# A change to a kernel

A Trainium2 kernel in raw Bass. Each change is traced through the code before it is run; then its result is given, and at the end why.

## The inputs

From the reference program:

~~~python
D_MODEL = 1024
BATCH = 1
SEQ = 256
DEPTH = 2
GRID_W = 64
CTX_LEN = 256
N_EVEN = (DEPTH + 1) // 2
N_ODD = DEPTH // 2
EPS = 1e-6
ROPE_BASE = 10000.0
BLOCK = 128
F_GROUPS = 4
F_GROUP_DIM = 128
F_WIDTH = F_GROUPS * F_GROUP_DIM
MLA_HEADS = 8
MLA_NOPE = 64
MLA_ROPE = 32
MLA_V = 64
MLA_Q_RANK = 384
MLA_KV_RANK = 256
MLA_WIDTH = MLA_HEADS * MLA_V
MLA_SCALE = 1.0 / math.sqrt(MLA_NOPE + MLA_ROPE)
EVEN_SPLITS = (F_WIDTH, F_WIDTH, MLA_Q_RANK, MLA_KV_RANK, MLA_ROPE, MLA_WIDTH)
EVEN_IN = sum(EVEN_SPLITS)
KV_COL0 = 2 * F_WIDTH + MLA_Q_RANK
KV_COL1 = KV_COL0 + MLA_KV_RANK + MLA_ROPE
EVEN_OUT = F_WIDTH + MLA_WIDTH
GQA_HEADS = 16
GQA_KV_HEADS = 4
GQA_GROUP = GQA_HEADS // GQA_KV_HEADS
GQA_HEAD_DIM = 64
WINDOW = 128
GQA_Q = GQA_HEADS * GQA_HEAD_DIM
GQA_KV = GQA_KV_HEADS * GQA_HEAD_DIM
GQA_WIDTH = GQA_Q
GQA_SCALE = 1.0 / math.sqrt(GQA_HEAD_DIM)
ODD_SPLITS = (GQA_Q, GQA_KV, GQA_KV, GQA_WIDTH)
ODD_IN = sum(ODD_SPLITS)
HEAD_DIM = 64
N_BRANCH = 4
def setup_inputs(seed=0):
    out = dict(first_inputs(seed))
    for name, value in second_inputs(seed + 1).items():
        if name != "x":
            out[name + "_2"] = value
    return out
def setup_inputs(seed=0):
    import zlib
    import numpy as np
    out = dict(_drawn_inputs(seed))
    spreads = {}
    factors = {'ctx': 3.235,
     'b_mod': 4.642,
     'norm_g': 8.0,
     'e_q_norm': 8.0,
     'e_w_qb': 4.067,
     'e_kv_norm': 8.0,
     'o_sink': 8.0,
     'b_ada_2': 3.238,
     'pool_scale_2': 24.47,
     'b_up_2': 8.0}
    for name, (base, spread) in spreads.items():
        noise = np.random.default_rng([zlib.crc32(name.encode()), seed]).standard_normal(out[name].shape)
        drawn = base * np.exp(spread * noise) if base else spread * noise
        out[name] = __import__('jax').numpy.asarray(drawn.astype(out[name].dtype))
    for name, factor in factors.items():
        out[name] = (out[name] * factor).astype(out[name].dtype)
    return out
~~~

## The kernel

This version passes the check below. Parts that the changes do not touch are left out, as marked.

~~~python
from contextlib import ExitStack
import concourse.bass as bass
from concourse import mybir
F32 = mybir.dt.float32
F32R = mybir.dt.float32r
I32 = mybir.dt.int32
ALU = mybir.AluOpType
ACT = mybir.ActivationFunctionType
AX_X = mybir.AxisListType.X
P = 128
D = 1024
KD = D // P
N = 256
TC = N // P
TALL = 2 * TC
COLS = 512
FW, QR, KVR, ROPE = 512, 384, 256, 32
# ... lines 18 to 23 stand in the diff
GATE0 = FORGET0 + FH
DFF = 4 * D
LAYERS = 2
# ... lines 27 to 30 left out
HEAD_SCALE = float(HD) ** -0.5
# ... lines 32 to 39 left out
K_ID, K_ONE, K_CAUSAL, K_WIN, K_ROPE = 0, 128, 256, 384, 512
# ... lines 41 to 60 left out
FIRST_MODS = [("shift0", 2, False), ("scale0", 2, False), ("shift1", 2, False),
# ... lines 62 to 66 left out
def mod_jobs(mods, c, group):
    _, streams, rows = mods[c]
    if not rows:
        return [(("mod", c), group)]
    return [(("mod", c, v, h), group) for v in range(streams) for h in range(2)]
def first_jobs():
    lo, hi, last = (0, 1, 2, 3), (4, 5, 6, 7), (7,)
    jobs = [(("vec",), last)] + [(("mod rows", c, h), lo) for c in range(PE_MODS) for h in range(2)]
    jobs += mod_jobs(FIRST_MODS, 0, (5,)) + mod_jobs(FIRST_MODS, 1, (6,))
    jobs += [(("xT", k), lo) for k in range(KD)]
    jobs += [(("fin", m), hi) for m in range(4)] + [(("fgate", m), lo) for m in range(4)]
    jobs += mod_jobs(FIRST_MODS, 2, lo)
    jobs += [(("qa", t), hi) for t in range(TALL)] + [(("kva", t), lo) for t in range(TALL)]
    jobs += mod_jobs(FIRST_MODS, 3, last)
# ... lines 81 to 85 left out
    jobs += [(("mgate", m), lo) for m in range(4)]
    jobs += [(("qaT", k), (4, 5)) for k in range(3)] + [(("kvaT", k), (4, 5)) for k in range(2)]
    jobs += [(("qb", h, t), lo) for h in range(2) for t in range(TALL)]
    jobs += [(("kvb", t, h), (6, 7)) for t in range(TALL) for h in range(2)]
    for h in range(MH):
        jobs += [(("qT", h), (0, 1)), (("kT", h), (2, 3))]
    for h in range(MH + 2):
        if h < MH:
            jobs += [(("S", h, i), (0, 1)) for i in range(3)]
        if 1 <= h <= MH:
# ... lines 96 to 98 left out
        if h == 3:
            jobs += mod_jobs(FIRST_MODS, 4, last)
    jobs += [(("eout", h, t), lo) for h in range(2) for t in range(TALL)]
    jobs += mod_jobs(FIRST_MODS, 5, last)
    jobs += [(("oxT", k), lo) for k in range(KD)]
# ... lines 104 to 120 stand in the diff
    jobs += [((s,), lo) for s in ("pin", "cb", "cc", "ch")] + [(("mqk", t), lo) for t in range(TC)]
    jobs += [((s,), lo) for s in ("mv", "fq", "fk", "fv", "forget")]
    jobs += [(("poolT", m), (4, 5)) for m in range(2)] + [(("mixT",), (6,))]
    jobs += [(("mqT",), (4,)), (("mkT",), (5,))]
    for a in range(10):
        if a < 8:
            jobs += [(("S", a), (4, 5))]
        if a in GATES_BESIDE:
            jobs += gate_jobs(GATES_BESIDE.index(a), lo)
# ... lines 130 to 133 left out
        if a in MODS_BESIDE:
            jobs += mod_jobs(LAYER_MODS, MODS_BESIDE.index(a), lo)
    jobs += gate_jobs(6, lo) + gate_jobs(7, lo)
    jobs += [(("o", h, t), lo) for h in range(2) for t in range(TC)]
    jobs += [(("x2T", i), hi) for i in range(4)] + mod_jobs(LAYER_MODS, 3, lo)
    for j in range(9):
        if j < 8:
            jobs += [(("up", j, i), lo) for i in range(2)]
        if j == 1:
            jobs += [(("down", t, h), (4 + 2 * t + h,)) for t in range(TC) for h in range(2)]
        if j in (6, 8):
            jobs += mod_jobs(LAYER_MODS, j // 2 + 1, lo)
# ... lines 146 to 151 left out
def place_jobs(jobs):
    turn, held, place = {}, [0] * 8, {}
    for name, group in jobs:
        n = turn.get(group, 0)
        turn[group] = n + 1
# ... lines 157 to 162 left out
LAYER_PLACE, LAYER_HELD = place_jobs(layer_jobs())
COUNTS = {
# ... lines 165 to 171 stand in the diff
    "high_ready": (len(FIRST_SPLIT), len(SPLIT_SLABS)), "u_ready": (KD, 12),
    "conv_ready": (0, 1), "merged": (0, 12), "norm1": (0, 1), "hdn_ready": (0, 8),
}
class Section:
    def __init__(self, layer=None):
        self.layer = layer
        self.place = FIRST_PLACE if layer is None else LAYER_PLACE
        self.mods = FIRST_MODS if layer is None else LAYER_MODS
# ... lines 180 to 194 left out
    def chunk(self, c, q):
        return q % 2, self.of(2 * len(FIRST_MODS), 2 * len(LAYER_MODS), 2 * c + q // 2)
# ... lines 197 to 211 left out
    def link(self, ins):
        self.n += 1
        ins.then_inc(self.sem, 1)
        self.eng.wait_ge(self.sem, self.sec.of(self.start, self.per, self.n))
# ... lines 216 to 218 left out
def program(nc, t, out):
    ctx = ExitStack()
    with ctx:
        def sb(name, shape, dt=F32, where=ctx):
            return where.enter_context(nc.sbuf_tensor(name, shape, dt))
# ... lines 224 to 234 left out
        mcol = sb("modulation_columns", [P, 2, 2 * KD])
# ... lines 236 to 239 left out
        nwt = sb("newton", [P, 4, TALL])
        nwi = sb("newton_bits", [P, 2, TALL], I32)
# ... lines 242 to 248 stand in the diff
        posf = sb("positions_float", [P, TC])
        ident = kst[:, K_ID:K_ID + P]
        ones = kst[:, K_ONE:K_ONE + P]
        causal = kst[:, K_CAUSAL:K_CAUSAL + P]
        window = kst[:, K_WIN:K_WIN + P]
# ... lines 254 to 260 left out
        ev = sb("even_v", [P, TALL, MH * NOPE], where=even)
# ... lines 262 to 271 left out
        qrow = A3[:, 0:TALL * MH * MHD].rearrange("p (t h n) -> p t h n", t=TALL, h=MH)
        krow = B3[:, 0:TALL * MH * MHD].rearrange("p (t h n) -> p t h n", t=TALL, h=MH)
# ... lines 274 to 280 left out
        qT_e = bigC[0:MHD, :].rearrange("p (h n) -> p h n", h=MH)
        kT_e = bigE[0:MHD, :].rearrange("p (h n) -> p h n", h=MH)
# ... lines 283 to 288 left out
        odd = ExitStack()
        xn_o = sb("odd_xn", [P, TALL, D], where=odd)
        hhigh_o = sb("odd_hT_high", [P, KD, 2 * N], F32R, where=odd)
        hlow_o = sb("odd_hT_low", [P, KD, 2 * N], F32R, where=odd)
        oq = sb("odd_q", [P, TC, D], where=odd)
        okr = sb("odd_k", [P, TALL, GKV, 2, HD], where=odd)
        ov = sb("odd_v", [P, TALL, GKV * HD], where=odd)
        oyT = sb("odd_yT", [P, KD, N], where=odd)
        orot = sb("odd_rotary_products", [P, 2, GH, HD // 2], where=odd)
        sink = sb("sinks", [P, 2, GH], where=odd)
        inputs = ExitStack()
        whigh_o = sb("odd_weights_high", [P, SSLOTS, WCOLS], F32R, where=inputs)
        wlow_o = sb("odd_weights_low", [P, SSLOTS, WCOLS], F32R, where=inputs)
# ... lines 302 to 313 stand in the diff
        hyb = ExitStack()
        xn = sb("xn", [P, TC, D], where=hyb)
# ... lines 316 to 331 left out
        vr = sb("v", [P, TC, 8, HD], where=hyb)
# ... lines 333 to 361 left out
        consts_in, vecs_in, x_in, sink_in, fing_in, kE_in, kH_in, pos_in = (sem(s) for s in (
# ... lines 363 to 365 left out
        S = {name: sem(name) for name in COUNTS}
# ... lines 367 to 449 left out
        def _(pool):
# ... lines 451 to 454 left out
            def mod_start(sec, c):
# ... lines 456 to 459 left out
                w, bias, c0 = mod_source(sec, c)
                for v in range(sec.mods[c][1] if sec.layer is not None or c >= PE_MODS else 0):
                    order.link(pool.memset(acc[v][:, b, :], 0.0))
                    take_wait(1)
                    pool.dma_start(acc[v][0:1, b, :], bias[c0:c0 + D].unsqueeze(0)).then_inc(acc_init[b], 16)
# ... lines 465 to 477 left out
                mod_chunks(sec, c)
            sec = Section()
# ... lines 480 to 485 stand in the diff
                order.section(sec, POOL_LINKS)
                def add_terms(j, i):
# ... lines 488 to 491 left out
                    pool.tensor_tensor(merged[:, m:m + 2, :], merged[:, m:m + 2, :],
                                       term[:, i, :].rearrange("p (m n) -> p m n", m=2), ALU.add
# ... lines 494 to 513 left out
        def _(pe):
            sec = Section()
            def start(job):
                b, before = sec.bank(job, 0)
                if sec.layer is not None or before > 0:
                    pe.wait_ge(free[b], before)
                return bank[b]
            owed, last = [], [None, True]
            def track(ins):
                if owed and not last[1]:
                    last[0].then_inc(owed.pop(0), 1)
                last[0], last[1] = ins, False
                return ins
            def product(*args, **kw):
                return track(pe.matmul(*args, **kw))
# ... lines 529 to 535 left out
            def done(ins, job):
                signal(ins, full[sec.bank(job, 0)[0]])
            def copied(job):
                b, n = sec.bank(job, 1)
                pe.wait_ge(free[b], n)
            def pay_owed(job):
                copied(job)
                o = bank[sec.bank(job, 0)[0]]
                while owed:
                    product(o[:, 0:1], ones, ones[:, 0:1], start=True, stop=True)
                    last[0].then_inc(owed.pop(0), 1)
# ... lines 547 to 573 left out
            def reduce_part(c):
                _, streams, rows = sec.mods[c]
                slot, before = sec.chunk(c, 3)
                pe.wait_ge(m_free[slot], before + 1)
                if rows:
                    for v in range(streams):
                        for h in range(2):
                            o = start(("mod", c, v, h))
                            ins = product(o[:, :], ones, acc[v][:, c % 2, COLS * h:COLS * h + COLS],
                                            start=True, stop=True)
                            done(ins, ("mod", c, v, h))
                else:
                    o = start(("mod", c))
                    for v in range(streams):
                        for k in range(KD):
                            ins = product(o[:, v * KD + k:v * KD + k + 1], acc[v][:, c % 2, P * k:P * k + P],
                                            ones[:, 0:1], start=True, stop=True)
                    done(ins, ("mod", c))
                signal(ins, S["acc_used"])
# ... lines 593 to 621 left out
            def turn(o, src, n, rows=P):
                return track(pe.transpose(o, src, ident[0:rows, 0:rows]))
            pe.wait_ge(consts_in, 16)
# ... lines 625 to 730 left out
            for h in range(MH + 2):
# ... lines 732 to 743 left out
                if 1 <= h <= MH:
                    a = h - 1
                    pe.wait_ge(S["p_ready"], a + 1)
# ... lines 747 to 753 left out
                if h >= 2:
                    a = h - 2
                    r = HD * (a % 2)
                    if a % 2 == 0:
                        pv = start(("PV", a // 2))
# ... lines 759 to 778 left out
            reduce_part(5)
# ... lines 780 to 792 left out
            for i in range(4):
                o = start(("oqT", i))
                for pr in range(2):
                    for tt in range(TC):
                        ins = turn(o[:, N * pr + P * tt:N * pr + P * tt + P],
                                   oq[:, tt, P * (2 * i + pr):P * (2 * i + pr) + P], P)
                done(ins, ("oqT", i))
# ... lines 800 to 802 left out
            for g in range(GKV):
                o = start(("okT", g))
# ... lines 805 to 854 stand in the diff
                u = lambda k: [uhigh[:, k, :], ulow[:, k, :]]
                ui = lambda k, i: [uhigh[:, k, P * i:P * i + P], ulow[:, k, P * i:P * i + P]]
# ... lines 857 to 861 left out
                def turn_xn(name, n0):
                    pe.wait_ge(S["xn_ready"], sec.at("xn_ready", n0))
                    for i in range(4):
                        o = start((name, i))
                        for j in range(2):
                            for tt in range(TC):
                                ins = turn(o[:, N * j + P * tt:N * j + P * tt + P],
                                           xn[:, tt, P * (2 * i + j):P * (2 * i + j) + P], P)
                        done(ins, (name, i))
                turn_xn("xT", TC)
                pe.wait_ge(lrow_in, l * (16 * 6) + 16 * 6)
                done(turn(start(("cols",))[:, 0:R_N], lrow[:, :], P, rows=R_N), ("cols",))
# ... lines 874 to 949 left out
                for a in range(10):
# ... lines 951 to 973 left out
                    if 1 <= a <= 8:
                        b = a - 1
                        pe.wait_ge(S["p_ready"], sec.at("p_ready", b + 1))
# ... lines 977 to 980 left out
                    if a >= 2:
                        b = a - 2
                        r = HD * (b % 2)
                        if b % 2 == 0:
                            pv = start(("PV", b // 2))
# ... lines 986 to 1001 left out
                for j in range(9):
# ... lines 1003 to 1009 left out
                    if j >= 1:
                        d = j - 1
                        pe.wait_ge(S["hdn_ready"], sec.at("hdn_ready", d + 1))
                        for s in range(2):
                            w = slab(f"down{d}", s)
                            for i in range(TC):
                                for h in range(2):
# ... lines 1017 to 1021 left out
                                    if d == 7 and s == 1:
                                        done(ins, ("down", i, h))
                            used(ins, f"down{d}", s)
                    if j == 6:
                        reduce_part(4)
                pay_owed(("mod", 5))
        @block.scalar
        def _(act):
# ... lines 1030 to 1032 left out
            def ready(job):
                b, n = sec.bank(job, 1)
                act.wait_ge(full[b], n)
                return bank[b]
            def release(ins, job):
# ... lines 1038 to 1043 stand in the diff
                b, n = sec.bank(job, 1)
                act.wait_ge(free[b], n)
            def high(*names):
                for name in names:
                    for h in range(2):
# ... lines 1049 to 1055 left out
                        act.activation(ring[:, s, 0:kn * cols], wring[:, slot, 0:kn * cols], ACT.Copy
# ... lines 1057 to 1059 left out
            def modulate(name, dst, parts):
                for c in parts:
                    copied(("mod", c))
                for k in range(KD):
# ... lines 1064 to 1066 left out
                    for v in range(2):
                        ins = act.activation(dst(k)[:, N * v:N * v + N], o[:, N * v:N * v + N], ACT.Identity,
                                             bias=mcol[:, 0, v * KD + k:v * KD + k + 1],
                                             scale=mcol[:, 1, v * KD + k:v * KD + k + 1])
                    release(ins, (name, k))
# ... lines 1072 to 1083 left out
            def copy_out(job, dst, src, scale=1.0):
                release(act.activation(dst, src, ACT.Copy, scale=scale), job)
# ... lines 1086 to 1121 left out
            for h in range(MH + 2):
                if h < MH:
                    b = h % 2
                    for i in range(TALL):
                        act.wait_ge(S["max_ready"], 3 * h + min(i, 2) + 1)
# ... lines 1127 to 1130 left out
                        ins = act.activation(prob_e[:, b, c0:c0 + n], src, ACT.Exp, bias=negmax[:, b, i:i + 1],
                                             accum_out=esum[:, b, i:i + 1])
                        if i != 2:
                            release(ins, job)
                if 1 <= h <= MH:
                    a = h - 1
                    for i in range(2):
                        o = ready(("PT", a, i))
                        copy_out(("PT", a, i), probT_e[:, a % 2, i, :], o[:, :])
# ... lines 1140 to 1142 left out
            act.dma_start(sink[:, 0, :], t["o_sink"].partition_broadcast(P) if False else
                          t["o_sink"].broadcast_to([P, GH])).then_inc(sink_in, 16)
# ... lines 1145 to 1149 left out
            for i in range(TALL):
                o = ready(("okv", i))
                if i < TC:
                    act.activation(ov[:, i, :], o[:, GKV * HD:2 * GKV * HD], ACT.Copy).then_inc(S["okv_act"], 1)
                else:
                    act.activation(ov[:, i, :], o[:, GKV * HD:2 * GKV * HD], ACT.Copy)
                    k = o[:, 0:GKV * HD].rearrange("p (g n) -> p g n", g=GKV)
                    for dup in range(2):
                        ins = act.activation(okr[:, i, :, dup, :], k, ACT.Copy)
                    release(ins, ("okv", i))
            high("og1")
            for m in range(4):
                tanh_tile(("og", m), ("og", m - 2) if m >= 2 else None, otanh[:, m % 2, :])
# ... lines 1163 to 1183 stand in the diff
            act.activation(rotary[:, 4, :], rotary[:, 3, :], ACT.Sin).then_inc(S["rotary_ready"], 1)
            with act.Fori(0, LAYERS) as l:
# ... lines 1186 to 1208 left out
                for g in range(4):
                    r = HD * (g % 2)
                    act.dma_start(wpool[r:r + HD, g // 2, r:r + HD],
# ... lines 1212 to 1214 left out
                def modulate_u(name, cols):
                    for i in range(4):
                        o = ready((name, i))
                        for j in range(2):
                            k = 2 * i + j
                            ins = act.activation(whole[:, k, :], o[:, N * j:N * j + N], ACT.Identity,
                                                 bias=cols[:, 0, k:k + 1], scale=cols[:, 1, k:k + 1])
# ... lines 1222 to 1225 left out
                def add_columns(job, dst, row):
                    o = ready(job)
                    for m in range(2):
                        ins = act.activation(dst[:, m, :], o[:, N * m:N * m + N], ACT.Identity,
                                             bias=lcol[:, row + m:row + m + 1])
# ... lines 1231 to 1245 left out
                act.activation(forget[:, 3, :], forget[:, 2, :], ACT.Ln, bias=1.0).then_inc(S["forget_act"], 1)
# ... lines 1247 to 1251 left out
                def gate_tanh(j):
                    for i in range(2):
# ... lines 1254 to 1256 left out
                        for m in range(2):
                            c = 4 * j + 2 * i + m
                            ins = act.activation(tanhg[:, i, N * m:N * m + N], o[:, N * m:N * m + N], ACT.Tanh,
                                                 bias=hcol[:, c:c + 1], scale=0.5)
                        release(ins, ("gate", j, i))
                for a in range(10):
                    if a < 8:
                        b = a % 2
                        o = ready(("S", a))
                        act.wait_ge(S["max_ready"], sec.at("max_ready", a + 1))
                        for i in range(TC):
                            c, n = P * i, P * (i + 1)
                            ins = act.activation(prob[:, b, c:c + n], o[:, c:c + n], ACT.Exp,
                                                 bias=negmax[:, b, i:i + 1], accum_out=esum[:, b, i:i + 1])
# ... lines 1271 to 1291 left out
                for j in range(8):
                    high(f"down{j - 1}" if j > 0 else "up1")
                    for i in range(2):
                        o = ready(("up", j, i))
                        for m in range(2):
                            c = R_UP + 4 * j + 2 * i + m
                            ins = act.activation(hdn[:, j % 2, 2 * i + m, :], o[:, N * m:N * m + N], ACT.Relu,
                                                 bias=lcol[:, c:c + 1])
# ... lines 1300 to 1304 left out
        def _(dve):
# ... lines 1306 to 1309 left out
            def ready(job):
                b, n = sec.bank(job, 1)
                dve.wait_ge(full[b], n)
                return bank[b]
            def release(ins, job):
                ins.then_inc(free[sec.bank(job, 0)[0]], 1)
            def copied(job):
                b, n = sec.bank(job, 1)
                dve.wait_ge(free[b], n)
            def gemv(c, q):
                b = c % 2
                _, streams, _ = sec.mods[c]
                slot, before = sec.chunk(c, q)
                dve.wait_ge(m_full[slot], before * 16 + 16)
                if q == 0:
                    dve.wait_ge(acc_init[b], sec.biases(c) * 16)
                first_block = sec.layer is None and c < 6
                w = mring[:, slot, :].rearrange("p (k n) -> p k n", k=4)
                for k in range(4):
                    for v in range(streams):
                        a = acc[v][:, b, COLS * (q // 2):COLS * (q // 2) + COLS]
                        col = (V_C + 8 * v if first_block else V_C2) + 4 * (q % 2) + k
                        ins = dve.scalar_tensor_tensor(out=a, in0=w[:, k, :], scalar=ccol[:, col:col + 1], in1=a,
                                                       op0=ALU.mult, op1=ALU.add)
                        if k == 3 and v == streams - 1:
                            ins.then_inc(m_free[slot], 1)
                            dve.wait_ge(m_free[slot], before + 1)
                        elif v == streams - 1:
                            link(ins)
# ... lines 1339 to 1374 left out
            def mod_columns(c, dst, scale, gains=None):
                _, streams, _ = sec.mods[c]
                o = ready(("mod", c))
                if sec.layer is None and c < PE_MODS:
                    cols = dst[:, scale, :]
                    bias = vcol[:, V_BM + KD * c:V_BM + KD * c + KD].unsqueeze(1).broadcast_to([P, 2, KD])
                    ins = dve.tensor_tensor(cols.rearrange("p (v k) -> p v k", v=2),
                                            o[:, 0:2 * KD].rearrange("p (k v) -> p v k", v=2), bias, ALU.add)
                    if scale:
                        link(ins)
                        for v in range(2):
                            d = dst[:, scale, KD * v:KD * v + KD]
                            ins = dve.scalar_tensor_tensor(out=d, in0=d, scalar=1.0, in1=gains, op0=ALU.add,
                                                           op1=ALU.mult)
                    release(ins, ("mod", c))
                    return
                for v in range(streams):
                    src, d = o[:, KD * v:KD * v + KD], dst[:, scale, KD * v:KD * v + KD]
                    if not scale:
                        ins = dve.tensor_copy(d, src)
                    elif gains is None:
                        ins = dve.tensor_scalar(d, src, 1.0, None, ALU.add)
                    else:
                        ins = dve.scalar_tensor_tensor(out=d, in0=src, scalar=1.0, in1=gains, op0=ALU.add,
                                                       op1=ALU.mult)
                release(ins, ("mod", c))
# ... lines 1401 to 1419 left out
            def maxima(src, h, i, signal=None):
                return dve.tensor_reduce(negmax[:, h % 2, i:i + 1], src, AX_X, ALU.max, negate=True)
            def normalise(blocks, h):
                for i, p in enumerate(blocks):
                    ins = dve.tensor_scalar(p, p, rsum[:, h % 2, i:i + 1], None, ALU.mult)
                ins.then_inc(S["p_ready"], 1)
# ... lines 1426 to 1432 left out
            def low(name, *parts):
                for h in parts or range(2):
# ... lines 1435 to 1438 left out
                    hi, lo = (whigh_o, wlow_o) if sec.layer is None else (whigh, wlow)
# ... lines 1440 to 1442 left out
            dve.wait_ge(consts_in, 16)
# ... lines 1444 to 1502 left out
            for i in range(TALL):
                ins = dve.tensor_copy(krow[:, i, :, NOPE:MHD], kpe[:, i, 0, :].unsqueeze(1).broadcast_to(
                    [P, MH, ROPE]))
            ins.then_inc(S["kpe_ready"], 1)
            gemv(4, 2)
            gemv(4, 3)
            for h in range(MH):
                o = ready(("kT", h))
                ins = dve.tensor_copy(kT_e[:, h, :], o[0:MHD, :])
                release(ins, ("kT", h))
            for h in range(MH + 2):
                if h < MH:
                    b = h % 2
                    for i in range(TC):
                        maxima(ready(("S", h, i))[:, :], h, i).then_inc(S["max_ready"], 1)
                    dve.tensor_reduce(negmax[:, b, 2:4], ready(("S", h, 2))[:, :].rearrange("p (i n) -> p i n", i=2),
                                      AX_X, ALU.max, negate=True).then_inc(S["max_ready"], 1)
                    if h >= 4:
                        gemv(5, h - 4)
                    copied(("S", h, 2))
                    link(dve.reciprocal(rsum[:, b, :], esum[:, b, :]))
                    normalise([prob_e[:, b, 0:COLS], prob_e[:, b, COLS:2 * COLS],
                               prob_e[:, b, 2 * COLS:2 * COLS + N], prob_e[:, b, 2 * COLS + N:3 * COLS]], h)
                if 1 <= h <= MH:
# ... lines 1527 to 1529 left out
                    release(ins, ("PT", a, 2))
                if h >= 3 and h % 2 == 1:
                    g = (h - 3) // 2
                    o = ready(("PV", g))
# ... lines 1534 to 1539 stand in the diff
                for i in range(TALL):
                    last = add_output(h, i, ("eout", h, i), grow_e[i // TC], etmp[:, i % 2, :], i)
            link(last)
# ... lines 1543 to 1552 left out
            link(dve.tensor_scalar(sink[:, 1, :], sink[:, 0, :], -1.0, None, ALU.mult))
            rot = [orot[:, s, :, :].rearrange("p h n -> p (h n)")[:, 0:8 * HD].rearrange(
                "p (h s n) -> p h s n", h=8, s=2) for s in range(2)]
            rotk = [r[:, 0:GKV] for r in rot]
            for h in range(2):
                low(("oq1", "okv")[h])
                for i in range(TC):
                    o = ready(("oq", h, i))[:, :].rearrange("p (h s n) -> p h s n", h=8, s=2)
                    ins = rotate(oq[:, i, COLS * h:COLS * h + COLS].rearrange("p (h s n) -> p h s n", h=8, s=2), o,
# ... lines 1562 to 1567 stand in the diff
                dve.wait_ge(S["okv_act"], i + 1)
                ins = rotate(okr[:, i, :, 0, :].rearrange("p g (s n) -> p g s n", s=2), o,
                             cos32[:, i, :], sin32[:, i, :], GKV, HD // 2, rotk, job=("okv", i))
# ... lines 1571 to 1574 left out
                gated_tile(("og", m), 8 + m, oyT[:, 2 * m:2 * m + 2, :].rearrange("p a n -> p (a n)"),
                           otanh[:, m % 2, :])
            for g in range(GKV):
# ... lines 1578 to 1616 stand in the diff
            y = rsqrt(TC, True)
            dve.wait_ge(fing_in, 16)
            for i in range(TC):
# ... lines 1620 to 1630 left out
            link(dve.tensor_scalar(rotary[:, 1, :], rotary[:, 0, :], 1.0 / (2.0 * 3.141592653589793), ROUND,
                                   ALU.mult, ALU.add))
            link(dve.tensor_scalar(rotary[:, 1, :], rotary[:, 1, :], ROUND, None, ALU.subtract))
            for part in (TWO_PI_1, TWO_PI_2, TWO_PI_3):
                src = 0 if part == TWO_PI_1 else 2
                link(dve.scalar_tensor_tensor(out=rotary[:, 2, :], in0=rotary[:, 1, :], scalar=-part,
                                              in1=rotary[:, src, :], op0=ALU.mult, op1=ALU.add))
# ... lines 1638 to 1640 left out
            dve.tensor_scalar(rotary[:, 3, :], rotary[:, 3, :], -1.0, 1.5707963267948966, ALU.mult, ALU.add
# ... lines 1642 to 1645 left out
            with dve.Fori(0, LAYERS) as l:
                sec = Section(l)
                order.section(sec, DVE_LINKS)
                def split_u(i):
                    src, hi, lo = (v[:, 2 * i:2 * i + 2, :] for v in (whole, uhigh, ulow))
                    link(dve.tensor_copy(hi, src))
                    dve.tensor_tensor(lo, src, hi.bitcast(F32), ALU.subtract).then_inc(S["u_ready"], 1)
# ... lines 1653 to 1741 left out
                for a in range(10):
                    if a < 8:
# ... lines 1744 to 1746 left out
                        maxima(o[:, P:3 * P], a, 1).then_inc(S["max_ready"], 1)
# ... lines 1748 to 1771 left out
                def residual(jobs, rows_in, signal):
                    for a in range(2):
                        if jobs == "o" and a == 1:
                            low("up0", 0)
                        for b in range(2):
# ... lines 1777 to 1785 left out
                            if h == 1:
                                link(ins)
                                last = statistics(i, [x[:, i, 0:COLS], x[:, i, COLS:D]])
# ... lines 1789 to 1806 left out
                for j in range(8):
# ... lines 1808 to 1810 left out
                    hid, hi, lo = (v[:, j % 2, :, :] for v in (hdn, hhigh, hlow))
                    link(dve.tensor_tensor(hid, hid, hid, ALU.mult))
                    link(dve.tensor_copy(hi, hid))
                    dve.tensor_tensor(lo, hid, hi.bitcast(F32), ALU.subtract).then_inc(S["hdn_ready"], 1)
# ... lines 1815 to 1860 left out
def kernel(**inputs):
# ... lines 1862 to 1867 left out
    for name, a in [(n, inputs[n]) for n in _INS] + list(tables().items()):
        a = _np.ascontiguousarray(a)
        arrays[f"in_{name}_dram"] = a
        args[name] = nc.dram_tensor(f"in_{name}_dram", a.shape, _mybir.dt.from_np(a.dtype), kind="ExternalInput").ap()
# ... lines 1872 to 1875 left out
~~~

## The check

Each version is built for the chip and then run in the instruction-level simulator with its race detector on. The run must end, and the outputs must be finite and agree with the reference within bounds. A version can fail by a data race, a semaphore race, a deadlock, NaN or inf, wrong values, a read of memory that it has not written, or a refusal by the build. The simulator fills memory that was never written with NaN and refuses most reads of bytes that still belong to an earlier tile.

## Change 1, to the kernel above

~~~diff
--- before.py
+++ after.py
@@ -18,6 +18,7 @@
 MH, NOPE = 8, 64
 MHD = NOPE + ROPE
 GH, GKV, HD = 16, 4, 64
+GPAIRS = GH // 2
 BW = 256
 FH = 4
 FORGET0 = 10 * BW
@@ -104,17 +105,18 @@
     jobs += [(("oq", h, t), hi) for h in range(2) for t in range(TC)]
     jobs += [(("okv", t), lo) for t in range(TALL)] + [(("og", m), hi) for m in range(4)]
     jobs += [(("oqT", i), lo) for i in range(4)] + [(("okT", g), lo) for g in range(GKV)]
-    for h in range(GH + 2):
-        if h < GH:
-            jobs += [(("OS", h, i), (0, 1)) for i in range(2)]
-        if 1 <= h <= GH:
-            jobs += [(("OPT", h - 1, i), (2, 3, 4)) for i in range(2)]
-        if h >= 2 and h % 2 == 0:
-            jobs += [(("OPV", (h - 2) // 2), (5, 6))]
-        if h == 6:
+    for p in range(GPAIRS + 2):
+        if p < GPAIRS:
+            jobs += [(("OS", p, i, j), lo) for i in range(TC) for j in range(2)]
+        if 1 <= p <= GPAIRS:
+            jobs += [(("OPT", p - 1, j, i), (4, 5, 6)) for j in range(2) for i in range(2)]
+        if p >= 2:
+            jobs += [(("OPV", p - 2), last)]
+        if p == 3:
             jobs += mod_jobs(FIRST_MODS, 6, last)
-    jobs += [(("oout", h, t), lo) for h in range(2) for t in range(TC)]
-    return jobs + mod_jobs(FIRST_MODS, 7, last)
+        if p == 7:
+            jobs += mod_jobs(FIRST_MODS, 7, last)
+    return jobs + [(("oout", h, t), lo) for h in range(2) for t in range(TC)]
 def layer_jobs():
     lo, hi = (0, 1, 2, 3), (4, 5, 6, 7)
     jobs = [(("xT", i), lo) for i in range(4)] + [(("cols",), (7,))]
@@ -165,7 +167,8 @@
     "dve_order": (0, 0), "act_order": (0, 0), "pool_order": (0, 0),
     "xn_ready": (2 * TALL, 2 * TC), "acc_used": (len(FIRST_MODS), len(LAYER_MODS)),
     "tanh_done": (12, 0), "q_lat": (4 + 4, 0), "kpe_ready": (1 + 2, 0), "okv_act": (2, 0),
-    "max_ready": (3 * MH + GH, 8), "exp_done": (GH, 0), "p_ready": (MH + GH, 8),
+    "max_ready": (3 * MH + GH, 8), "exp_done": (GH, 0), "p_ready": (MH, 8),
+    "masks_ready": (1, 0), "rsum_ready": (GPAIRS, 0), "op_ready": (4 * GPAIRS, 0),
     "x_out": (1, 1), "cols_ready": (0, 1), "angles_ready": (1, 0), "rotary_ready": (1, 0),
     "ctanh_done": (1, 0), "rotated": (0, 2), "forget_act": (0, 1), "forget_ready": (0, 1),
     "silu_ready": (1, 0), "split_free": (len(FIRST_SPLIT), len(SPLIT_SLABS)),
@@ -242,7 +245,8 @@
         negmax = sb("negated_maxima", [P, 2, TALL])
         esum = sb("exp_sums", [P, 2, TALL])
         rsum = sb("reciprocal_sums", [P, 2, TALL])
-        esink = sb("exp_sinks", [P, 2, TC])
+        esink = sb("exp_sinks", [P, 2, 2 * TC])
+        masks = sb("rounded_masks", [P, 3, P], F32R)
         rotary = sb("rotary_angles", [P, 6, TC * 8])
         posi = sb("positions", [P, TC], I32)
         idle = sb("carriers_of_waits", [P, 8 + TALL])
@@ -302,12 +306,12 @@
         inputs.close()
         oqT = sb("odd_qT", [P, KD, N], where=odd)
         okT = sb("odd_kT", [P, GKV, 2 * N], where=odd)
-        oprobT = sb("odd_probT", [P, 2, 2, 2 * N], where=odd)
+        oprob = sb("odd_prob", [P, 2, 2, TC, 2 * N], where=odd)
+        oprobT = sb("odd_probT", [P, 2, 2, 2, 2 * N], where=odd)
         odd.close()
         def whole_o(k):
             return orot[:, k % 2, :, :].rearrange("p h n -> p (h n)")
         oflat = xn_o[:, :, :].rearrange("p t n -> p (t n)")
-        oprob = oflat[:, 0:2 * 2 * COLS].rearrange("p (b i n) -> p b i n", b=2, i=2)
         otanh = oflat[:, 2 * 2 * COLS:3 * 2 * COLS].rearrange("p (b n) -> p b n", b=2)
         otmp = oflat[:, 2 * 2 * COLS:3 * 2 * COLS].rearrange("p (b n) -> p b n", b=2)
         fing = oflat[:, 3 * 2 * COLS:4 * 2 * COLS]
@@ -480,6 +484,13 @@
             order.section(sec)
             for c in range(len(FIRST_MODS)):
                 mod_part(sec, c)
+            for p in range(GPAIRS):
+                pool.wait_ge(S["rsum_ready"], p + 1)
+                for j in range(2):
+                    for i in range(TC):
+                        w = oprob[:, p % 2, j, i, :]
+                        pool.tensor_scalar(w, w, rsum[:, p % 2, TC * j + i:TC * j + i + 1], None, ALU.mult
+                                           ).then_inc(S["op_ready"], 1)
             with pool.Fori(0, LAYERS) as l:
                 sec = Section(l)
                 sec.next_layer = l * 0 + (LAYERS - 1)
@@ -805,50 +816,57 @@
                 for i in range(TALL):
                     ins = turn(o[:, P * i:P * i + P], okr[:, i, g, :, :].rearrange("p a b -> p (a b)"), P)
                 done(ins, ("okT", g))
-            for h in range(GH + 2):
-                if h < GH:
-                    r, g = HD * (h % 2), h // (GH // GKV)
-                    copied(("oqT", h // 4))
+            pe.wait_ge(S["masks_ready"], 1)
+            for p in range(GPAIRS + 2):
+                if p < GPAIRS:
+                    g = p // 2
+                    copied(("oqT", p // 2))
                     copied(("okT", g))
-                    for i in range(TC):
-                        o = start(("OS", h, i))
-                        product(o[:, :], oqT[r:r + HD, h // 2, P * i:P * i + P], okT[r:r + HD, g, :],
+                    tiles = {(i, j): start(("OS", p, i, j)) for i in range(TC) for j in range(2)}
+                    for (i, j), o in tiles.items():
+                        r = HD * j
+                        product(o[:, :], oqT[r:r + HD, p, P * i:P * i + P], okT[r:r + HD, g, :],
                                   start=True, stop=True)
+                    for (i, j), o in tiles.items():
                         other = P * (1 - i)
-                        ins = product(o[:, other:other + P], ident, causal if i == 0 else window,
+                        ins = product(o[:, other:other + P], masks[:, 0, :], masks[:, 1 + i, :],
                                         start=False, stop=True, skip_group_check=True)
-                        done(ins, ("OS", h, i))
-                if 1 <= h <= GH:
-                    a = h - 1
-                    pe.wait_ge(S["p_ready"], MH + a + 1)
-                    for i in range(2):
-                        o = start(("OPT", a, i))
+                        done(ins, ("OS", p, i, j))
+                if 1 <= p <= GPAIRS:
+                    a = p - 1
+                    for j in range(2):
+                        pe.wait_ge(S["op_ready"], 4 * a + TC * (j + 1))
+                        for i in range(2):
+                            o = start(("OPT", a, j, i))
+                            for n in range(2):
+                                for q in range(TC):
+                                    c = P * (2 * i + n)
+                                    ins = turn(o[:, N * n + P * q:N * n + P * q + P],
+                                               oprob[:, a % 2, j, q, c:c + P], P)
+                            done(ins, ("OPT", a, j, i))
+                if p >= 2:
+                    a = p - 2
+                    g = a // 2
+                    pv = start(("OPV", a))
+                    for j in range(2):
+                        for i in range(2):
+                            copied(("OPT", a, j, i))
+                    for kb in range(TALL):
                         for j in range(2):
-                            for q in range(2):
-                                c = P * (2 * i + j)
-                                ins = turn(o[:, N * j + P * q:N * j + P * q + P], oprob[:, a % 2, q, c:c + P], P)
-                        done(ins, ("OPT", a, i))
-                if h >= 2:
-                    a = h - 2
-                    r, g = HD * (a % 2), a // (GH // GKV)
-                    if a % 2 == 0:
-                        pv = start(("OPV", a // 2))
-                    copied(("OPT", a, 0))
-                    copied(("OPT", a, 1))
-                    for kb in range(TALL):
-                        ins = product(pv[r:r + HD, 0:N], ov[:, kb, HD * g:HD * g + HD],
-                                        oprobT[:, a % 2, kb // 2, N * (kb % 2):N * (kb % 2) + N],
-                                        start=(kb == 0), stop=(kb == 3))
-                    if a % 2 == 1:
-                        done(ins, ("OPV", a // 2))
-                if h == 6:
+                            r = HD * j
+                            ins = product(pv[r:r + HD, 0:N], ov[:, kb, HD * g:HD * g + HD],
+                                            oprobT[:, a % 2, j, kb // 2, N * (kb % 2):N * (kb % 2) + N],
+                                            start=(kb == 0), stop=(kb == 3))
+                    done(ins, ("OPV", a))
+                if p == 3:
                     reduce_part(6)
+                if p == 7:
+                    reduce_part(7)
             for g in range(8):
                 copied(("OPV", g))
             for h in range(2):
                 tokens_out(both(f"oout{h}"), [("oout", h, i) for i in range(TC)],
                            lambda k, i: oyT[:, k, P * i:P * i + P], COLS)
-            reduce_part(7)
             pay_owed(("mod", 7))
             with pe.Fori(0, LAYERS) as l:
                 sec = Section(l)
@@ -1038,6 +1056,10 @@
                 ins.then_inc(free[sec.bank(job, 0)[0]], 1)
             act.dma_start(kst[:, :], t["constants"]).then_inc(consts_in, 16)
             act.dma_start(kE[:, :], t["even_constants"]).then_inc(kE_in, 16)
+            act.wait_ge(consts_in, 16)
+            act.activation(masks[:, 0, :], ident, ACT.Copy)
+            act.activation(masks[:, 1, :], causal, ACT.Copy)
+            act.activation(masks[:, 2, :], window, ACT.Copy).then_inc(S["masks_ready"], 1)
             with nc.allow_non_contiguous_dma(reason="256 positions, one to a partition"):
                 act.dma_start(posi[:, :], t["positions_2"].rearrange("o (t p) -> p (o t)", p=P)).then_inc(pos_in, 16)
             def copied(job):
@@ -1163,21 +1185,23 @@
             for i in range(4):
                 o = ready(("oqT", i))
                 copy_out(("oqT", i), oqT[:, 2 * i:2 * i + 2, :], o[:, :].rearrange("p (a n) -> p a n", a=2), scale=HEAD_SCALE)
-            for h in range(GH + 2):
-                if h < GH:
-                    b = h % 2
-                    act.wait_ge(S["max_ready"], 3 * MH + h + 1)
-                    for i in range(TC):
-                        o = ready(("OS", h, i))
-                        ins = act.activation(oprob[:, b, i, :], o[:, :], ACT.Exp, bias=negmax[:, b, i:i + 1],
-                                             accum_out=esum[:, b, i:i + 1])
-                        release(ins, ("OS", h, i))
-                    act.activation(esink[:, b, :], negmax[:, b, 0:TC], ACT.Exp, bias=sink[:, 0, h:h + 1]
-                                   ).then_inc(S["exp_done"], 1)
-                if 1 <= h <= GH:
-                    a = h - 1
-                    o = ready(("OPT", a, 0))
-                    copy_out(("OPT", a, 0), oprobT[:, a % 2, 0, :], o[:, :])
+            for p in range(GPAIRS + 1):
+                b = p % 2
+                for j in range(2):
+                    if p < GPAIRS:
+                        h = 2 * p + j
+                        act.wait_ge(S["max_ready"], 3 * MH + h + 1)
+                        for i in range(TC):
+                            o = ready(("OS", p, i, j))
+                            n = TC * j + i
+                            ins = act.activation(oprob[:, b, j, i, :], o[:, :], ACT.Exp, bias=negmax[:, b, n:n + 1],
+                                                 accum_out=esum[:, b, n:n + 1])
+                            release(ins, ("OS", p, i, j))
+                        act.activation(esink[:, b, TC * j:TC * j + TC], negmax[:, b, TC * j:TC * j + TC], ACT.Exp,
+                                       bias=sink[:, 0, h:h + 1]).then_inc(S["exp_done"], 1)
+                    if p >= 1:
+                        o = ready(("OPT", p - 1, 1, j))
+                        copy_out(("OPT", p - 1, 1, j), oprobT[:, (p - 1) % 2, 1, j, :], o[:, :])
             act.wait_ge(S["x_out"], 1)
             act.wait_ge(S["angles_ready"], 1)
             act.activation(rotary[:, 5, :], rotary[:, 2, :], ACT.Sin)
@@ -1534,6 +1558,8 @@
                     ins = dve.scalar_tensor_tensor(out=eyT[:, 4 + g, :], in0=o[:, :], scalar=0.5,
                                                    in1=eyT[:, 4 + g, :], op0=ALU.mult, op1=ALU.mult)
                     release(ins, ("PV", g))
+            for q in range(4):
+                gemv(6, q)
             for v in range(2):
                 copied(("mod", 4, v, 1))
             for h in range(2):
@@ -1562,6 +1588,7 @@
                                  cos32[:, i, :], sin32[:, i, :], 8, HD // 2, rot, job=("oq", h, i))
                     ins.then_inc(S["q_lat"], 1)
                     dve.wait_ge(S["q_lat"], 4 + 2 * h + i + 1)
+                gemv(7, h)
             low("og0")
             for i in range(TC):
                 o = ready(("okv", i))[:, 0:GKV * HD].rearrange("p (h s n) -> p h s n", h=GKV, s=2)
@@ -1578,39 +1605,49 @@
                 o = ready(("okT", g))
                 ins = dve.tensor_copy(okT[:, g, :], o[:, :])
                 release(ins, ("okT", g))
-            for h in range(GH + 2):
-                if h < GH:
-                    b = h % 2
-                    for i in range(TC):
-                        ins = maxima(ready(("OS", h, i))[:, :], h, i)
-                    link(ins)
-                    dve.tensor_scalar(negmax[:, b, 0:TC], negmax[:, b, 0:TC], sink[:, 1, h:h + 1], None, ALU.min
-                                      ).then_inc(S["max_ready"], 1)
-                    if h < 8:
-                        gemv(6 + h // 4, h % 4)
-                    dve.wait_ge(S["exp_done"], h + 1)
-                    link(dve.tensor_tensor(esum[:, b, 0:TC], esum[:, b, 0:TC], esink[:, b, :], ALU.add))
-                    link(dve.reciprocal(rsum[:, b, 0:TC], esum[:, b, 0:TC]))
-                    normalise([oprob[:, b, 0, :], oprob[:, b, 1, :]], h)
-                if 1 <= h <= GH:
-                    a = h - 1
-                    o = ready(("OPT", a, 1))
-                    ins = dve.tensor_copy(oprobT[:, a % 2, 1, :], o[:, :])
-                    release(ins, ("OPT", a, 1))
-                if h >= 3 and h % 2 == 1:
-                    g = (h - 3) // 2
+            for p in range(GPAIRS + 2):
+                b = p % 2
+                if p < GPAIRS:
+                    def pair_max(i, j):
+                        n = TC * j + i
+                        return dve.tensor_reduce(negmax[:, b, n:n + 1], ready(("OS", p, i, j))[:, :], AX_X, ALU.max,
+                                                 negate=True)
+                    def with_sink(j):
+                        m = negmax[:, b, TC * j:TC * j + TC]
+                        dve.tensor_scalar(m, m, sink[:, 1, 2 * p + j:2 * p + j + 1], None, ALU.min
+                                          ).then_inc(S["max_ready"], 1)
+                    pair_max(0, 0)
+                    pair_max(0, 1)
+                    link(pair_max(1, 0))
+                    with_sink(0)
+                    link(pair_max(1, 1))
+                    with_sink(1)
+                if 1 <= p <= GPAIRS:
+                    for i in range(2):
+                        o = ready(("OPT", p - 1, 0, i))
+                        ins = dve.tensor_copy(oprobT[:, (p - 1) % 2, 0, i, :], o[:, :])
+                        release(ins, ("OPT", p - 1, 0, i))
+                if p < GPAIRS:
+                    dve.wait_ge(S["exp_done"], 2 * p + 2)
+                    link(dve.tensor_tensor(esum[:, b, :], esum[:, b, :], esink[:, b, :], ALU.add))
+                    dve.reciprocal(rsum[:, b, :], esum[:, b, :]).then_inc(S["rsum_ready"], 1)
+                if p >= 2:
+                    g = p - 2
                     o = ready(("OPV", g))
                     ins = dve.scalar_tensor_tensor(out=oyT[:, g, :], in0=o[:, 0:N], scalar=0.5,
                                                    in1=oyT[:, g, :], op0=ALU.mult, op1=ALU.mult)
                     release(ins, ("OPV", g))
-                if h == 7:
+                if p == 3:
+                    gemv(7, 2)
                     mod_columns(6, mcol, 0)
+                if p == 4:
+                    gemv(7, 3)
+            mod_columns(7, mcol, 1)
             copied(("mod", 5, 0, 1))
             for h in range(2):
                 for i in range(TC):
                     last = add_output(h, i, ("oout", h, i), grow1, otmp[:, i % 2, :], i)
             link(last)
-            mod_columns(7, mcol, 1)
             for i in range(TC):
                 ins = statistics(i, [x[:, i, 0:COLS], x[:, i, COLS:D]])
             link(ins)
~~~

### Trace

1. The hunks, in order.
 - Constant `GPAIRS = 8`.
 - `first_jobs`: `OS` goes to banks 0-3 with four jobs a pair, `OPT` to (4, 5, 6) with four a pair, and `OPV` to `last = (7,)`. `mod 6` follows `OPV 1` (p == 3), `mod 7` moves to p == 7, and `oout` comes last.
 - `COUNTS`: `p_ready` falls to `MH`; `masks_ready`, `rsum_ready` and `op_ready` are new.
 - SBUF: `esink` widens, `masks` [128, 3, 128] F32R is new, `oprob` becomes its own tensor, `oprobT` doubles, and the `oflat` view of `oprob` goes.
 - Pool: a normalising loop over `oprob`, incrementing `op_ready`.
 - PE: a pair loop, mask products from `masks`, `reduce_part(6)` at p == 3 and `reduce_part(7)` at p == 7.
 - ACT: writes `masks`; pair loop of exponentials and of `OPT` j = 1 copies.
 - DVE: `gemv(6, q)` before `eout`, `gemv(7, h)` in the query loop, then a pair loop; `mod_columns(7, mcol, 1)` moves to just after that loop.

2. Semaphore totals.
 - `with_sink` runs twice for each of 8 pairs, so `max_ready` ends at 24 + 16 = 3*MH + GH.
 - `exp_done` ends at 16 and `rsum_ready` at 8; `op_ready` gets 2*2*8 = 32 = 4*GPAIRS.
 - `normalise` is now called in this section only by the even heads, so `p_ready` ends at 8 = MH, and the layers' `sec.at("p_ready", ...)` starts from there.
 - `masks_ready` is incremented once. The totals agree.

3. Are the masks written and legal? ACT waits `consts_in` for 16, writes three [128, 128] slices as F32R, and increments on the third. The Trainium skill describes ScalarE's queue as strict FIFO, and PE does `pe.wait_ge(S["masks_ready"], 1)` before the loop. The mask product reads `masks[:, 0, :]` and `masks[:, 1 + i, :]`, both F32R, and accumulates with `start=False` on columns that the full 512-column product has just written. Each of the four tiles has its own bank, so no other group's start clears its bits. Writer, name and order are all present.

4. `oprob[b]` reuse. ACT rewrites it at p after `ready(("OS", p, i, j))`. PE issues `OS` p after the transposes of `OPT` p-2, made in trip p-1. The Trainium skill says matmuls start and complete in program order, so `full` for `OS` p implies those transposes have read `oprob[b]`. Pool's writes for p-2 precede them through `pe.wait_ge(S["op_ready"], 4 * a + TC * (j + 1))`: for a = 0 the values are 2 and 4, for a = 7 they are 30 and 32. This closes.

5. `rsum[b]` reuse. Pool reads `rsum` for p-2 while DVE rewrites it at p. Before its reciprocal, DVE takes `ready(("OPT", p - 1, 0, i))`. PE made that tile after `op_ready` reached 4(p-1)+2, which exceeds 4(p-2)+4 = 4(p-1). At p = 2 the wait is for 6, and the pair 0 scalings account for the first 4. Pool has finished with the old value.

6. `negmax`, `esum` and `esink`. DVE rewrites `negmax[b]` at p, having waited for `exp_done` 2(p-2)+2 two trips earlier. ACT rewrites `esum` and `esink` after the `max_ready` of p, which DVE issues after the p-2 reciprocal, with several links between. Within a trip, `link(pair_max(1, 0))` covers `pair_max(0, 0)` before `with_sink(0)`, and `link(pair_max(1, 1))` covers `pair_max(0, 1)`. No gap shows.

7. `oprobT` reuse. ACT and DVE write the halves at p for pair p-1 into parity (p-1) % 2; the last reader of that parity is `OPV` p-3, issued by PE in trip p-1. `OPT` p-1 is transposed in trip p, later than that, and both copies wait on its `full`. Ordered.

8. The modulation chunks. The chunks of 6 and 7 are consumed in the old sequence. `gemv(6, ...)` needs accumulator 0, freed by `reduce_part(4)`; `gemv(7, 0)` needs accumulator 1, freed by `reduce_part(5)`, which PE issues before the query tiles. Pool's normalising loop starts after all of `mod_part`. Chunks (7, 2) and (7, 3) need the slots of (7, 0) and (7, 1), both consumed before the pair loop, so Pool can reach `rsum_ready`. The body of `mod_part` is left out.

9. Space. `oprob` adds 2*2*2*512*4 = 16384 bytes a partition, `oprobT` 8192 more and `masks` 1536. They overlay the closed `inputs` region, whose slot sizes are left out. The total cannot be formed, and neither can the lifetime of weight slots that `oprob` might overlay.

10. Bank 7. From p = 2, PE, DVE and the job list must agree on its order. The list gives OPV 0 (p=2), OPV 1 and mod 6 (p=3), OPV 2, OPV 3, OPV 4, OPV 5 and mod 7 (p=7), OPV 6 (p=8), OPV 7 (p=9). PE follows the same order: `pv = start(("OPV", a))` and then `if p == 7: reduce_part(7)`.

11. Does DVE drain bank 7 in that order? First trip to test, p = 3: DVE takes `ready(("OPV", 1))`, releases it, runs `gemv(7, 2)` and then `mod_columns(6, mcol, 0)`, which releases `mod 6`. At p = 4 PE's `start(("OPV", 2))` needs that release and gets it. This trip closes.

12. Trip p = 7. DVE releases OPV 5; PE's `reduce_part(7)` then passes `pe.wait_ge(free[b], before)`. `gemv(7, 3)` ran at p = 4, so its `m_free` wait passes too. PE writes `mod 7` into bank 7 and signals `full[7]`. Let F be the number of earlier jobs in bank 7, counting through OPV 5. Now `free[7] = F` and `full[7] = F + 1`.

13. Trip p = 8. PE reaches `pv = start(("OPV", 6))`, whose place is after `mod 7`, so it waits for `free[7] >= F + 1`. Who supplies that increment? `mod 7` is a column job, and its only printed release is in `mod_columns(7, mcol, 1)`, which stands at the level of `for p in range(GPAIRS + 2):`, after the loop. In trip p = 8 DVE first copies `OPT` (7, 0, i), which PE has produced before the stop, then executes `o = ready(("OPV", g))` with g = 6, waiting for `full[7] >= F + 2`. PE signals that only after OPV 6.

14. Can anything break the cycle? PE waits for DVE's release of `mod 7`. DVE waits for OPV 6, and the release lies behind that wait and the one for OPV 7 in its stream. ACT's loop ends at p = 8 with `OPT` 7 and touches neither job; Pool's normalising loop ends at pair 7. The numbering in `place_jobs` is partly left out, but `start` and `ready` use it throughout as a count of jobs per bank. The old list had mod 7 after everything else, and OPV in (5, 6), so no OPV came behind it.

15. Remaining place: `pay_owed(("mod", 7))` would write bank 7 after the `copied(("OPV", g))` loop, so it harms nothing, but PE never reaches it.

16. Weighing. The `mod 7` / `OPV 6` cycle on bank 7 is certain on every schedule. No earlier fault follows from the printed lines; the overlay in step 9 cannot be judged. The forecast is that the run stops in the odd attention at p = 8, with PE and DVE waiting on each other.

Verdict before the run: it deadlocks (chance of passing: 3 in 100).

### Result

The version deadlocked.

~~~text
DeadlockException: Deadlock detected!
simulate(): machine quiescent with 9 timeline(s) still parked — deadlock:
  Core 0: DVE waits for PE, PE waits for ACT, ACT waits for DVE.
  The program has branches, so an instruction said to be still to come may never run.
  Core 0: DVE is stuck at I-8761 (TensorScalarPtr, kernel.py:1637): bank_full7 (Sem119) is 24 and must be >= 25. PE I-2892 (Matmult, kernel.py:539) would add 1, but comes 9 instructions after I-2883, where PE is stuck; 8 more instructions would add to it.
  Core 0: PE is stuck at I-2883 (EventSemaphore, just before kernel.py:539): bank_free7 (Sem127) is 23 and must be >= 24. ACT I-7413 (Activation, kernel.py:1244) would add 1, but comes 284 instructions after I-6763, where ACT is stuck; 9 more instructions would add to it.
  Core 0: ACT is stuck at I-6763 (EventSemaphore, just before kernel.py:1207): x_out (Sem157) is 0 and must be >= 1. DVE I-8821 (TensorScalarPtr, kernel.py:1657) would add 1, but comes 33 instructions after I-8761, where DVE is stuck; 1 more instruction would add to it.
  Core 0: PL is stuck at I-771 (TensorTensor, kernel.py:458): m_free0 (Sem108) is 16 and must be >= 17. DVE I-9059 (TensorScalarPtr, kernel.py:1356) would add 1, but comes 148 instructions after I-8761, where DVE is stuck; 11 more instructions would add to it.
  Core 0: SP is stuck at I-119 
~~~

## Trying a fix

Step 13 found this. With F = 23, PE's `bank_free7` 23, needing 24, is `start(("OPV", 6))`, and DVE's `bank_full7` 24, needing 25, is its `ready`. Releasing `mod 7` between OPV 5 and OPV 6 keeps the bank order; ACT merely waits behind DVE.

~~~diff
--- before.py
+++ after.py
@@ -1643,5 +1643,6 @@
                 if p == 4:
                     gemv(7, 3)
-            mod_columns(7, mcol, 1)
+                if p == 7:
+                    mod_columns(7, mcol, 1)
             copied(("mod", 5, 0, 1))
             for h in range(2):
~~~

At p = 7 DVE releases OPV 5, PE produces `mod 7`, and DVE drains it before asking for OPV 6; `gemv(7, 3)` was at p = 4. Counts and space are unchanged. The earlier write of `mcol[:, 1]` follows the odd modulation, likely its last reader. Later code has not yet run, so the output, the layers or the overlay of `oprob` could still hide a fault; a pass is more likely. Chance of passing: 85 in 100.

The patched version passed the check.

The run confirms that draining `mod 7` inside trip 7 ends the deadlock and that no later fault in the checked program stops the run or spoils its outputs; the patched version was not run on a chip. The patch cures the fault and keeps the new bank plan whole. DVE now waits for `mod 7` before trip 8, an order that bank 7 requires anyway. That `mcol[:, 1]` had its last earlier reader before this rests on left-out lines.

## Why change 1 failed

Jobs that share a bank must be drained in the order in which they are placed there, because `start` and `ready` count that bank's jobs; the rule comes from the code. Before the change, no `OPV` job shared a bank with `mod 7`, so a late drain held up none. A chip would hang too: the semaphore waits are unsatisfiable, which the Trainium skill's page "Debugging Trainium Hangs" lists as a usual cause.

The trace in hindsight. The forecast was right, and steps 12 to 14 decided it. Step 9 is false in "They overlay the closed `inputs` region" as it covers `masks` and `oprobT`: `masks` is made without `where=odd`, so it lives in the outer `ctx` for the whole program; of the three, only `oprob` and `oprobT` are allocated after `inputs.close()`, and `oqT`, `okT` and `oprob` fill the region's 32768 bytes, so `oprobT` starts behind it. Step 9's open space total and overlay doubt are settled under the check by the patched version, which keeps these tensors. Steps 8 and 14 leaned on left-out bodies of `mod_part` and `place_jobs`; the counter values in the message fit the numbering that step 14 assumed, and the passing run bears out step 8.

To carry over. When a change alters which jobs share a counted PSUM bank, or their order there, write out that bank's job order and check that no job's release lies, in its consumer's stream or through other waits, behind a wait for a later job there.
